# A change to a kernel

A Trainium2 kernel in raw Bass. Each change is traced through the code before it is run; then its result is given, and at the end why.

## The inputs

From the reference program:

~~~python
D_MODEL = 1024
BATCH = 1
SEQ = 1024
DEPTH = 2
CHUNK = 64
N_META = 16
DA_HEADS = 4
DA_HEAD_DIM = 64
DA_QK_W = DA_HEADS * 2 * DA_HEAD_DIM
DA_V_W = DA_HEADS * 2 * DA_HEAD_DIM
SW_HEADS = 8
SW_KV_HEADS = 2
SW_GROUP = SW_HEADS // SW_KV_HEADS
SW_HEAD_DIM = 64
SW_Q_W = SW_HEADS * SW_HEAD_DIM
SW_KV_W = SW_KV_HEADS * SW_HEAD_DIM
WINDOW = 128
WIN_CHUNKS = WINDOW // CHUNK
N_BUCKETS = 32
MAX_DISTANCE = 128
N_BIAS_HEADS = DA_HEADS + SW_HEADS
D_FF = ((8 * D_MODEL // 3 + 255) // 256) * 256
OFF_AK = DA_QK_W
OFF_AV = 2 * DA_QK_W
OFF_BQ = OFF_AV + DA_V_W
OFF_BK = OFF_BQ + SW_Q_W
OFF_BV = OFF_BK + SW_KV_W
OFF_GA = OFF_BV + SW_KV_W
OFF_GB = OFF_GA + D_MODEL
D_IN = OFF_GB + D_MODEL
ALPHA = (2 * DEPTH) ** 0.25
BETA = (8 * DEPTH) ** -0.25
LN_EPS = 1e-5
RMS_EPS = 1e-5
Q_BLOCK = 128
NEG_INF = -1e30
kernel_name = 'hybrid_diffattn_swa_sinks_streaming_encoder'
_drawn_inputs = setup_inputs
def setup_inputs(seed: int = 0) -> dict:
    key = jax.random.key(seed)
    ks = jax.random.split(key, 24)
    def nrm(k, shape, scale):
        return jax.random.normal(k, shape, jnp.float32) * scale
    return {
        'x': nrm(ks[0], (BATCH, SEQ, D_MODEL), 1.0),
        'meta_tokens': nrm(ks[1], (N_META, D_MODEL), 1.0),
        'ln_in_g': 1.0 + nrm(ks[2], (D_MODEL,), 0.05),
        'ln_in_b': nrm(ks[3], (D_MODEL,), 0.05),
        'rel_bias': nrm(ks[4], (N_BUCKETS, N_BIAS_HEADS), 0.5),
        'w_in': nrm(ks[5], (DEPTH, D_MODEL, D_IN), D_MODEL ** -0.5),
        'lambda_q1': nrm(ks[6], (DEPTH, DA_HEAD_DIM), 0.1),
        'lambda_k1': nrm(ks[7], (DEPTH, DA_HEAD_DIM), 0.1),
        'lambda_q2': nrm(ks[8], (DEPTH, DA_HEAD_DIM), 0.1),
        'lambda_k2': nrm(ks[9], (DEPTH, DA_HEAD_DIM), 0.1),
        'subln_g': 1.0 + nrm(ks[10], (DEPTH, 2 * DA_HEAD_DIM), 0.05),
        'sinks': nrm(ks[11], (DEPTH, SW_HEADS), 0.5),
        'w_proj_a': nrm(ks[12], (DEPTH, DA_V_W, D_MODEL), BETA * DA_V_W ** -0.5),
        'w_proj_b': nrm(ks[13], (DEPTH, SW_Q_W, D_MODEL), BETA * SW_Q_W ** -0.5),
        'w_out': nrm(ks[14], (DEPTH, D_MODEL, D_MODEL), BETA * D_MODEL ** -0.5),
        'ln1_g': 1.0 + nrm(ks[15], (DEPTH, D_MODEL), 0.05),
        'ln1_b': nrm(ks[16], (DEPTH, D_MODEL), 0.05),
        'w_ffn_in': nrm(ks[17], (DEPTH, D_MODEL, 2 * D_FF), D_MODEL ** -0.5),
        'w_ffn_out': nrm(ks[18], (DEPTH, D_FF, D_MODEL), BETA * D_FF ** -0.5),
        'ln2_g': 1.0 + nrm(ks[19], (DEPTH, D_MODEL), 0.05),
        'ln2_b': nrm(ks[20], (DEPTH, D_MODEL), 0.05),
    }
def setup_inputs(seed=0):
    import zlib
    import numpy as np
    out = dict(_drawn_inputs(seed))
    spreads = {}
    factors = {'meta_tokens': 2.742,
     'lambda_q1': 64.0,
     'lambda_k1': 8.0,
     'lambda_q2': 8.0,
     'lambda_k2': 8.0,
     'subln_g': 8.0,
     'sinks': 35.375}
    for name, (base, spread) in spreads.items():
        noise = np.random.default_rng([zlib.crc32(name.encode()), seed]).standard_normal(out[name].shape)
        drawn = base * np.exp(spread * noise) if base else spread * noise
        out[name] = __import__('jax').numpy.asarray(drawn.astype(out[name].dtype))
    for name, factor in factors.items():
        out[name] = (out[name] * factor).astype(out[name].dtype)
    return out
~~~

## The kernel

This version passes the check below. Parts that the changes do not touch are left out, as marked.

~~~python
import math
import numpy as np
import concourse.bass as bass
from concourse import mybir
F32 = mybir.dt.float32
F32R = mybir.dt.float32r
ALU = mybir.AluOpType
ACT = mybir.ActivationFunctionType
P = 128
DEPTH = 2
D = 1024
KT = D // P
META = 16
SEQ = 1024
TOK = META + SEQ
CHUNK = 64
DA_HEADS, SW_HEADS, SW_KV = 4, 8, 2
HD = 64
D_FF = 2816
FT = D_FF // P
FGROUPS = (8, 8, 6)
ALPHA = (2 * DEPTH) ** 0.25
LN_EPS = 1e-5
RMS_EPS = 1e-5
NEG = -1e30
N_BUCKETS, MAX_DISTANCE = 32, 128
N_BIAS = DA_HEADS + SW_HEADS
CH = [(0, 348), (348, 346), (694, 346)]
NCH = len(CH)
CW = 348
V_SLABS = 7
DA_SLABS = 8
SW_SLABS = 3
M_SLABS = 3 * KT
O_SLABS = KT
S_DA = V_SLABS
S_SW = S_DA + DA_SLABS
S_M = S_SW + SW_SLABS
S_O = S_M + M_SLABS
S_F = S_O + O_SLABS
SLABS = S_F + sum(2 * n + KT for n in FGROUPS)
TILES = 1 + SEQ // P
Q0 = [0] + [META + P * t for t in range(TILES - 1)]
NQ = [META] + [P] * (TILES - 1)
HEADS = DA_HEADS + SW_HEADS // SW_KV
BOFF = TOK - 1
BW = TOK + P
WOFF, WW = 2 * P + META, 3 * P + META
DCOL = TOK - P
SWD, SWF, SWD1, SWN, SWW = 64, 192, 208, 336, 352
SWP = 64
PC_LAM, PC_SUB, PC_SINK, PC_G1, PC_B1, PC_G2, PC_B2 = 0, 2, 3, 11, 19, 27, 35
NPAR = 43
class Lin:
    def __init__(self, c=0, t=()):
        self.c, self.t = c, tuple(t)
    def __add__(self, n):
        return Lin(self.c + n, self.t)
    def __mul__(self, n):
        return Lin(self.c * n, [(r, k * n) for r, k in self.t])
    def value(self):
        e = self.c
        for r, k in self.t:
            e = r * k + e
        return e
def at_least(n):
    return n.value() if isinstance(n, Lin) else n
def past(n):
    return at_least(n + 1)
class Groups:
    def __init__(self, n, beside):
        self.bank = [4 + i % 2 if i in beside else i % 6 for i in range(n)]
        self.total = [self.bank.count(b) for b in range(6)]
    def before(self, b, g):
        return self.bank[:g].count(b)
    def uses(self, L, b, g, per=0, reg=None):
        t = [(L, self.total[b])]
        if reg is not None:
            t.append((reg, self.before(b, g + per) - self.before(b, g)))
        return Lin(self.before(b, g), t)
    def at(self, L, g, per=0, reg=None):
        b = self.bank[g]
        assert reg is None or b == self.bank[g + per]
        count = Lin(g, [(L, len(self.bank))] + ([(reg, per)] if reg is not None else []))
        return count, b, self.uses(L, b, g, per, reg)
G_DA, G_M = 3 * S_DA, 3 * S_M
G_O = G_M + 12 * KT
G_F = G_O + 3 * O_SLABS
GR = Groups(3 * SLABS + 3 * KT, range(G_DA, G_M))
def is_da(hh):
    return hh < DA_HEADS
def p_cols(hh, i):
    if is_da(hh):
        return 0, Q0[i] + NQ[i]
    return (SWP + SWD, SWP + SWD + META) if i == 0 else (SWP + (SWD if i == 1 else 0), SWP + SWD1)
def blocks(hh, i):
    if is_da(hh):
        return [(0, META, 0, 0)] + [(META + P * j, P, 1 + j, 0) for j in range(i)]
    if i == 0:
        return [(SWP + SWD, META, 0, m) for m in range(2)]
    out = []
    for m in range(2):
        if i >= 2:
            out.append((0, P, i - 1, m))
        out += [(SWP + SWD, P, i, m), (SWP + SWF, META, 0, m)]
    return out
def batches(hh, i):
    return -(-len(blocks(hh, i)) // 4)
def runs(bl, b0):
    out = []
    for j in range(b0, min(b0 + 4, len(bl))):
        if out and out[-1][2] == bl[j][1]:
            out[-1][1] = j + 1
        else:
            out.append([j, j + 1, bl[j][1]])
    return out
TRB = [0]
# ... lines 118 to 120 left out
def term(reg, per):
    return [(reg, per)] if reg is not None else []
def slabn(L, s, per=0, reg=None):
    return Lin(s, [(L, SLABS)] + term(reg, per))
def tile(L, hh, i, reg=None):
    return Lin(TILES * hh + i, [(L, HEADS * TILES)] + term(reg, 2 * TILES))
def da_tile(L, hh, i, reg=None):
    return Lin(TILES * hh + i, [(L, DA_HEADS * TILES)] + term(reg, 2 * TILES))
def sw_tile(L, hh, i):
    return Lin(TILES * (hh - DA_HEADS) + i, [(L, (HEADS - DA_HEADS) * TILES)])
def trs(L, hh, i, reg=None):
    return Lin(TRB[TILES * hh + i], [(L, TRB[-1])] + term(reg, TRB[2 * TILES]))
def tpar(hh, i):
    return (TILES * hh + i) % 2
def steps(hhs):
    return [(hh, i) for hh in hhs for i in range(TILES)]
def fill(hh, i):
    if is_da(hh):
        return [divmod(i - 1, NCH)] if 1 <= i <= 6 else []
    return [(0, (i - 1) // 2)] if hh < HEADS - 1 and i in (1, 3, 5) else []
def fill_slab(hh):
    return S_DA + 2 * hh if is_da(hh) else S_SW + hh - DA_HEADS
def fill_group(L, hh, so, c, reg):
    return GR.at(L, 3 * (fill_slab(hh) + so) + c, 12 if reg is not None else 0, reg)
def ln_steps():
    return [(c if c < NCH else None, c - 1 if c else None) for c in range(NCH + 1)]
def bucket_onehot():
    half, exact = N_BUCKETS // 2, N_BUCKETS // 4
    d = np.arange(BW) - BOFF
    n = np.abs(d)
    large = exact + (np.log(np.maximum(n, 1).astype(np.float32) / np.float32(exact))
                     / np.float32(math.log(MAX_DISTANCE / exact)) * np.float32(half - exact)).astype(np.int32)
    b = np.where(d > 0, half, 0) + np.where(n < exact, n, np.minimum(large, half - 1))
    return (np.arange(N_BUCKETS)[:, None] == b[None, :]).astype(np.float32)
def build(nc, xT, wst, par, lnin, lamv, table, onehot, eye, outT):
    def sem(name):
        return nc.alloc_semaphore(name)
    top = [2176]
    def place(name, shape, dt=F32, at=None):
        o = top[0] if at is None else at
        end = o + -(-4 * int(np.prod(shape[1:])) // 32) * 32
        if at is None:
            top[0] = end
        return nc.alloc_sbuf_tensor_at(name, shape, dt, offset=o), end
# ... lines 165 to 171 left out
    pr, o = place("pr", [P, 2, 2, TOK], at=o)
    aT, o = place("aT", [P, 2, TILES, P], at=o)
    osb, o = place("osb", [P, P], at=o)
    junk, o = place("junk", [P, P], at=o)
# ... lines 176 to 185 left out
    T, _ = place("T", [P, 2, TOK])
# ... lines 187 to 191 left out
    parb, _ = place("parb", [P, DEPTH, NPAR])
    cur, _ = place("cur", [P, NPAR])
    lng, _ = place("lng", [P, 2 * KT])
    stat, _ = place("stat", [P, 2, 16])
# ... lines 196 to 198 left out
    SQ, STD, RSTD, HALF = 0, 4 * CW, 5 * CW, 3 * CW
    scb = [nc.alloc_psum_tensor(f"scores{m}", [P, 2 * 512], F32) for m in range(2)]
    bank = [scb[b // 2][:, 512 * (b % 2):512 * (b % 2) + 512] for b in range(4)]
    bank += [nc.alloc_psum_tensor(f"bank{i}", [P, 512], F32)[:, :] for i in range(4, 8)]
    TB, OB = bank[6], bank[7]
    brows = nc.dram_tensor("brows", [N_BIAS, BW], F32, kind="Internal").ap()
    drep = nc.dram_tensor("drep", [DA_HEADS, P, BW], F32, kind="Internal").ap()
    wrep = nc.dram_tensor("wrep", [SW_HEADS, P, WW], F32, kind="Internal").ap()
# ... lines 207 to 214 left out
    exp_ready, sink_exp, den_ready, recip_ready, coef_ready, half_ready, a_ready = (
        sem("exp_ready"), sem("sink_exp"), sem("den_ready"), sem("recip_ready"), sem("coef_ready"),
        sem("half_ready"), sem("a_ready"))
    tr_ready, tr_evac, av_ready, sq_o, ms_ready, rms_ready, o_ready, ot_ready, ot_evac = (
        sem("tr_ready"), sem("tr_evac"), sem("av_ready"), sem("sq_o"), sem("ms_ready"), sem("rms_ready"),
        sem("o_ready"), sem("ot_ready"), sem("ot_evac"))
    at_clear, pad_ready, cur_ready = sem("at_clear"), sem("pad_ready"), sem("cur_ready")
    ghi_ready, g_ready, merged = sem("ghi_ready"), sem("g_ready"), sem("merged")
# ... lines 223 to 233 left out
    BACC = 1 + NCH * KT
    MACC = 1 + NCH * (KT - 1)
# ... lines 236 to 238 left out
    def _(sp):
        for dst, src in ((ident, eye), (parb, par), (lng, lnin), (tab, table), (oh, onehot)):
            sp.dma_start(dst[:], src).then_inc(par_landed, 16)
        sp.dma_start(lamb[:], lamv.partition_broadcast(P)).then_inc(par_landed, 16)
        for c0, cw in CH:
# ... lines 244 to 254 left out
        with sp.Fori(0, DEPTH * SLABS // 2 - 1) as i:
            for j in range(2):
                sp.wait_ge(wlo_ready, at_least(Lin(1 + j, [(i, 2)])))
                sp.dma_start(wraw[:, j], wst[bass.ds(i * 2 + (2 + j), 1)].rearrange("a p k m -> p (a k) m")) \
                    .then_inc(raw_landed[j], 16)
        sp.wait_ge(wlo_ready, at_least(DEPTH * SLABS - 1))
# ... lines 261 to 265 left out
    def _(pe):
        X, G = (xhi, xlo), (ghi, glo)
        for primed in (group_ready, scores_ready, tr_ready, ot_ready):
            pe.sem_inc(primed, 1)
        def group(src, k0, nk, slot, c, g):
            _, b, uses = g
            c0, cw = CH[c]
            pe.wait_ge(bank_free[b], past(uses))
            hi, lo = src
            for k in range(k0, k0 + nk):
                for n, (w, x) in enumerate(((whi, hi), (whi, lo), (wlo, hi))):
                    mm = pe.matmul(bank[b][:, 0:cw], w[:, slot, k], x[:, k, c0:c0 + cw],
                                   start=(k == k0 and n == 0), stop=(k == k0 + nk - 1 and n == 2))
            mm.then_inc(group_ready, 1)
        def layer_norm(n):
            for c, d in ln_steps():
# ... lines 282 to 288 left out
                if d is not None:
                    c0, cw = CH[d]
                    pe.wait_ge(sqsum, at_least(n * 21 + 7 * (d + 1)))
                    if d:
                        pe.wait_ge(std_ready, at_least(n * 3 + d))
                    pe.matmul(TB[:, 0:cw], ones[:, :], acc[:, c0:c0 + cw], start=True, stop=True) \
                        .then_inc(var_ready, 1)
        def scores(L, hh, i, reg):
            q0, nq, qp = Q0[i], NQ[i], hh % 2
            t = tile(L, hh, i, reg)
            kp = qp if is_da(hh) else 0
            for m in range(2):
                rows = slice(HD * m, HD * m + HD)
                q = Q[rows, qp, q0:q0 + nq]
                if t.c or m:
                    pe.wait_ge(scores_used, past(t * 2 + (m - 1)))
                    if i == 0:
                        pe.sem_inc(pe_waits, 1)
                if is_da(hh):
                    for k0 in range(0, q0 + nq, 512):
                        kw = min(512, q0 + nq - k0)
                        if k0 < 1024:
                            dst = bank[2 * m + k0 // 512][0:nq, 0:kw]
                        else:
                            if m == 0:
                                pe.wait_ge(o_ready, past(t + (-1)))
                            else:
                                pe.wait_ge(scores_ready, past(t * 2 + 1))
                            dst = OB[0:nq, 256 + META * m:256 + META * m + kw]
                        mm = pe.matmul(dst, q, K[rows, kp, k0:k0 + kw], start=True, stop=True)
                elif i == 0:
                    mm = pe.matmul(bank[2 * m][0:nq, SWD:SWD + META], q, K[rows, kp, 0:META], start=True, stop=True)
                else:
                    prev = CHUNK if i >= 2 else 0
                    pe.matmul(bank[2 * m][:, SWD - prev:SWD + P], q, K[rows, kp, q0 - prev:q0 + P],
                              start=True, stop=True)
                    mm = pe.matmul(bank[2 * m][:, SWF:SWF + META], q, K[rows, kp, 0:META], start=True, stop=True)
                mm.then_inc(scores_ready, 1)
        def out_transpose(L, hh, i, reg):
            nq = NQ[i]
            pe.wait_ge(o_ready, past(tile(L, hh, i, reg) + 1))
            if i == 0:
                pe.sem_inc(pe_waits, 1)
            pe.transpose(TB[:, 0:nq], osb[0:nq, :], ident[0:nq, 0:nq]).then_inc(ot_ready, 1)
        def transposes(L, hh, i, reg):
            t, nq, par = tile(L, hh, i, reg), NQ[i], tpar(hh, i)
            bl, tr = blocks(hh, i), trs(L, hh, i, reg)
            pe.wait_ge(a_ready, at_least(t + 1))
            if not is_da(hh) and i >= 2:
                pe.wait_ge(pad_ready, at_least(Lin(1, [(L, 1)])))
            pe.wait_ge(ot_evac, past(t))
            if i == 0:
                pe.sem_inc(pe_waits, 1)
            for b0 in range(0, len(bl), 4):
                if b0:
                    pe.wait_ge(tr_evac, at_least(tr + b0 // 4))
                for j, (col, nk, _, m) in enumerate(bl[b0:b0 + 4]):
                    mm = pe.transpose(TB[0:nk, P * j:P * j + nq], pr[0:nq, par, m, col:col + nk],
                                      ident[0:nq, 0:nq])
                mm.then_inc(tr_ready, 1)
        def values(L, hh, i, reg):
            t, nq, par = tile(L, hh, i, reg), NQ[i], tpar(hh, i)
            bl = blocks(hh, i)
            pe.wait_ge(tr_evac, at_least(trs(L, hh, i, reg) + batches(hh, i)))
            pe.wait_ge(o_ready, past(t))
            pe.sem_inc(pe_waits, 1)
            if is_da(hh):
                if i == TILES - 2:
                    pe.wait_ge(scores_used, past(t * 2 + 4))
                    pe.sem_inc(pe_waits, 1)
                if i == 0:
                    pe.wait_ge(at_clear, at_least(Lin(1, [(L, 1)])))
                    pe.sem_inc(pe_waits, 1)
                for j, (_, nk, vt, _) in enumerate(bl):
                    v = V[0:nk, vt, bass.ds(reg * (2 * P) + P * hh, P)]
                    mm = pe.matmul(OB[:, 0:P], aT[0:nk, par, j, :], v, start=(j == 0), stop=(j == len(bl) - 1))
            else:
                per = len(bl) // 2
                for j, (_, nk, vt, m) in enumerate(bl):
                    mm = pe.matmul(OB[0:nq, HD * m:HD * m + HD], aT[0:nk, par, j, 0:nq],
                                   V[0:nk, vt, 4 * P + HD * m:4 * P + HD * m + HD],
                                   start=(j % per == 0), stop=(j % per == per - 1))
            mm.then_inc(av_ready, 1)
        def attention(L, hhs, reg):
            st = steps(hhs)
            for n in range(-1, len(st) + 1):
                if n + 1 < len(st):
                    hh, i = st[n + 1]
                    if i == 0:
                        for b in (4, 5):
                            pe.wait_ge(bank_free[b], past(GR.uses(L, b, 3 * fill_slab(hh), 12 if reg is not None else 0, reg)))
                            pe.sem_inc(pe_waits, 1)
                    scores(L, hh, i, reg)
                if 0 <= n < len(st):
                    hh, i = st[n]
                    for so, c in fill(hh, i):
                        s = fill_slab(hh) + so
                        if c == 0:
                            pe.wait_ge(wlo_ready, at_least(slabn(L, s, 4, reg) + 1))
                        group(X, 0, KT, s % 2, c, fill_group(L, hh, so, c, reg))
                if n >= 1:
                    out_transpose(L, *st[n - 1], reg)
                if 0 <= n < len(st):
                    transposes(L, *st[n], reg)
                    values(L, *st[n], reg)
        pe.wait_ge(par_landed, 96)
        for j, (c0, cw) in enumerate(((0, 512), (512, 512), (1024, BW - 1024))):
            mm = pe.matmul(bank[j][0:N_BIAS, 0:cw], tab[:, :], oh[:, c0:c0 + cw], start=True, stop=True)
        mm.then_inc(brow_psum, 1)
        pe.wait_ge(brow_ready, 1)
        pe.wait_ge(cst_ready, 3)
        layer_norm(Lin(0))
        with pe.Fori(0, DEPTH) as L:
            for s in range(V_SLABS):
                pe.wait_ge(wlo_ready, at_least(slabn(L, s) + 1))
                for c in range(NCH):
                    if s == 0:
                        pe.wait_ge(x_ready, at_least(Lin(8 * c + 8, [(L, 48)])))
                    group(X, 0, KT, s % 2, c, GR.at(L, 3 * s + c))
                if 1 <= s <= 5:
                    v = s - 1
                    for c in range(NCH):
                        _, b, uses = GR.at(L, 3 * v + c)
                        pe.wait_ge(bank_free[b], past(uses + 1))
                    for b in range(3):
                        if b != 1:
                            pe.wait_ge(vtr_used, past(Lin(3 * v + max(b - 1, 0), [(L, 15)])))
                        for j in range(4 * b, min(4 * b + 4, TILES)):
                            mm = pe.transpose(bank[6 + b % 2][0:NQ[j], P * (j - 4 * b):P * (j - 4 * b) + P],
                                              pr[:, 0, 0, Q0[j]:Q0[j] + NQ[j]], ident[:, :])
                        mm.then_inc(vtr_ready, 1)
            for b in range(4):
# ... lines 421 to 470 left out
    def _(act):
        def split_hi(sn, slot, rawn):
            act.wait_ge(raw_landed[slot], at_least(rawn))
            act.activation(whi[:, slot], wraw[:, slot], ACT.Copy).then_inc(whi_ready, 1)
        def next_hi(L, s, g, per=0, reg=None):
            act.wait_ge(group_ready, past(g[0]))
            split_hi(slabn(L, s + 1, per, reg), (s + 1) % 2,
                     Lin(16 * ((s + 1) // 2 + 1), [(L, 8 * SLABS)] + term(reg, 8 * per)))
        def evac(g, dst, c, func=ACT.Copy, scale=1.0):
            count, b, _ = g
            act.wait_ge(group_ready, past(count + 1))
            act.activation(dst, bank[b][:, 0:CH[c][1]], func, scale=scale).then_inc(bank_free[b], 1)
        def layer_norm(n, gb, k0):
            for c, d in ln_steps():
# ... lines 485 to 493 left out
                if d is not None:
                    c0, cw = CH[d]
                    act.wait_ge(var_ready, at_least(n * 3 + (d + 1)))
                    if d:
                        act.wait_ge(rstd_ready, at_least(n * 3 + d))
                    act.activation(scr[:, STD:STD + cw], TB[:, 0:cw], ACT.Sqrt, bias=cst[:, 1:2]) \
                        .then_inc(std_ready, 1)
                    for k in range(KT):
                        act.wait_ge(xn_ready, at_least(n * 24 + (8 * d + k + 1)))
                        act.activation(y[:, k, c0:c0 + cw], y[:, k, c0:c0 + cw], ACT.Identity,
                                       bias=gb[:, k0 + KT + k:k0 + KT + k + 1],
                                       scale=gb[:, k0 + k:k0 + k + 1]).then_inc(xf_ready, 1)
        def load_bias(buf, h):
            for p0, c0, c1 in ((0, 0, TOK - CHUNK), (CHUNK, TOK - CHUNK, TOK)):
                src = bass.AP(tensor=drep.tensor, offset=h * (P * BW) + (p0 * (BW - 1) + BOFF - DCOL + c0),
                              ap=[[BW - 1, P - p0], [1, c1 - c0]])
                act.dma_start(T[p0:P, buf, c0:c1], src).then_inc(bias_landed[buf], 16)
        def load_window_bias(j):
            for p0, p1, c0, w, d0 in ((0, CHUNK, 0, CHUNK, -CHUNK),
                                      (0, P, SWD, CHUNK, 0), (CHUNK, P, SWD + CHUNK, CHUNK, CHUNK),
                                      (0, P, SWF, META, -(META + P)),
                                      (0, P, SWD1, CHUNK, 0), (CHUNK, P, SWD1 + CHUNK, CHUNK, CHUNK),
                                      (0, P, SWN, META, -META)):
                src = bass.AP(tensor=wrep.tensor, offset=P * WW * j + p0 * (WW - 1) + WOFF + d0,
                              ap=[[WW - 1, p1 - p0], [4 * P * WW, 2], [1, w]])
                act.dma_start(swb[p0:p1, j % 2, :, c0:c0 + w], src).then_inc(sbias_landed[j % 2], 16)
        def exps(L, hh, i, reg):
            t, par, nq = tile(L, hh, i, reg), tpar(hh, i), NQ[i]
            c0, c1 = p_cols(hh, i)
            act.wait_ge(nmx_ready, at_least(t + 1))
            for m in range(2):
                nmx = stat[0:nq, par, 2 + m:3 + m]
                act.activation(pr[0:nq, par, m, c0:c1], pr[0:nq, par, m, c0:c1], ACT.Exp, bias=nmx,
                               accum_out=stat[0:nq, par, 4 + m:5 + m]).then_inc(exp_ready, 1)
                if not is_da(hh):
                    sink = PC_SINK + hh - DA_HEADS + 4 * m
                    act.activation(stat[0:nq, par, 6 + m:7 + m], cur[0:nq, sink:sink + 1], ACT.Exp,
                                   bias=nmx).then_inc(sink_exp, 1)
        def attention(L, hhs, reg):
            st = steps(hhs)
            for n in range(-1, len(st) + 1):
                if n + 1 < len(st) and st[n + 1][1] == 0:
                    hh = st[n + 1][0]
                    act.wait_ge(scores_used, past(tile(L, hh, 0, reg) * 2))
                    if is_da(hh):
                        load_bias((hh + 1) % 2, reg * 2 + 1 if hh == 0 else reg * (-2) + 2)
                    elif hh < HEADS - 1:
                        load_window_bias(hh + 1 - DA_HEADS)
                if n >= 1 and is_da(st[n - 1][0]):
                    hh, i = st[n - 1]
                    par, nq = tpar(hh, i), NQ[i]
                    act.wait_ge(av_ready, at_least(tile(L, hh, i, reg) + 1))
                    act.activation(junk[0:nq, :], OB[0:nq, 0:P], ACT.Square,
                                   accum_out=stat[0:nq, par, 10:11]).then_inc(sq_o, 1)
                if n + 1 < len(st):
                    exps(L, *st[n + 1], reg)
                if 0 <= n < len(st):
                    hh, i = st[n]
                    for so, c in fill(hh, i):
                        s, nxt = fill_slab(hh) + so, hh + 1
                        g = fill_group(L, hh, so, c, reg)
                        c0, cw = CH[c]
                        if c == 0:
                            next_hi(L, s, g, 4, reg)
                            act.wait_ge(scores_ready, past(tile(L, hh, 0, reg) * 2))
                        evac(g, (Q, K)[so][:, nxt % 2, c0:c0 + cw], c, scale=(0.125, 1.0)[so])
                if n >= 1:
                    hh, i = st[n - 1]
                    q0, nq = Q0[i], NQ[i]
                    act.wait_ge(ot_ready, past(tile(L, hh, i, reg) + 1))
                    if is_da(hh):
                        dst = y[:, bass.ds(reg * 2 + hh, 1), q0:q0 + nq].rearrange("p a q -> p (a q)")
                        act.activation(dst, TB[:, 0:nq], ACT.Copy, scale=cur[:, PC_SUB:PC_SUB + 1]) \
                            .then_inc(ot_evac, 1)
                    else:
                        act.activation(y[:, hh, q0:q0 + nq], TB[:, 0:nq], ACT.Copy).then_inc(ot_evac, 1)
                if 0 <= n < len(st):
                    hh, i = st[n]
                    t, par, nq = tile(L, hh, i, reg), tpar(hh, i), NQ[i]
                    bl, tr = blocks(hh, i), trs(L, hh, i, reg)
                    if n >= 2:
                        act.wait_ge(av_ready, at_least(t + (-1)))
                    for b0 in range(0, len(bl), 4):
                        act.wait_ge(tr_ready, past(tr + (b0 // 4 + 1)))
                        for a0, a1, nk in runs(bl, b0):
                            src = TB[0:nk, P * (a0 - b0):P * (a1 - b0)].rearrange("p (b q) -> p b q", q=P)
                            ins = act.activation(aT[0:nk, par, a0:a1, 0:nq], src[:, :, 0:nq], ACT.Copy)
                        ins.then_inc(tr_evac, 1)
        for primed in (*bank_free, ot_evac):
            act.sem_inc(primed, 1)
        act.wait_ge(lam_sum, 2 * DEPTH)
        act.activation(lams[:, :, :], lams[:, :, :], ACT.Exp).then_inc(lam_exp, 1)
        split_hi(Lin(0), 0, 16)
        act.wait_ge(mask_ready, 2)
        act.wait_ge(rep_landed, 16 * N_BIAS)
        load_bias(0, 0)
        act.wait_ge(cst_ready, 3)
        act.wait_ge(par_landed, 96)
        layer_norm(Lin(0), lng, 0)
        with act.Fori(0, DEPTH) as L:
            act.wait_ge(scores_used, past(Lin(0, [(L, 2 * HEADS * TILES)])))
            load_window_bias(0)
            for s in range(V_SLABS):
                next_hi(L, s, GR.at(L, 3 * s))
                for c in range(NCH):
                    c0, cw = CH[c]
                    g = GR.at(L, 3 * s + c)
                    if s < 5:
                        if c == 0 and s:
                            act.wait_ge(vtr_ready, at_least(Lin(3 * s, [(L, 15)])))
                        evac(g, pr[:, 0, 0, c0:c0 + cw], c)
                    else:
                        evac(g, (Q, K)[s - 5][:, 0, c0:c0 + cw], c, scale=(0.125, 1.0)[s - 5])
            act.wait_ge(cur_ready, at_least(Lin(1, [(L, 1)])))
            with act.Fori(0, DA_HEADS // 2) as h:
# ... lines 609 to 619 left out
            with act.Fori(0, O_SLABS // 2) as m:
                for r in range(2):
                    next_hi(L, S_O + r, GR.at(L, G_O + 3 * r, 6, m), 2, m)
            layer_norm(Lin(1, [(L, 2)]), cur, PC_G1)
            s, g, hs = S_F, G_F, 0
            for n in FGROUPS:
# ... lines 626 to 635 left out
                s, g = s + KT, g + 3 * KT
            layer_norm(Lin(2, [(L, 2)]), cur, PC_G2)
    @block.vector
    def _(dve):
# ... lines 640 to 659 left out
        def output(L, hh, i, reg):
            t, par, nq = tile(L, hh, i, reg), tpar(hh, i), NQ[i]
            dve.wait_ge(ot_ready, past(t))
            if is_da(hh):
                dve.wait_ge(rms_ready, at_least(da_tile(L, hh, i, reg) + 1))
                dve.tensor_scalar(osb[0:nq, :], OB[0:nq, 0:P], stat[0:nq, par, 12:13], None, ALU.mult) \
                    .then_inc(o_ready, 1)
            else:
                dve.wait_ge(av_ready, at_least(t + 1))
                dve.tensor_copy(osb[0:nq, :], OB[0:nq, 0:P]).then_inc(o_ready, 1)
        def combine(L, hh, i, reg):
            t, par, nq = tile(L, hh, i, reg), tpar(hh, i), NQ[i]
            c0, c1 = p_cols(hh, i)
            st = lambda a, b: stat[0:nq, par, a:b]
            p = [pr[0:nq, par, m, c0:c1] for m in range(2)]
            dve.wait_ge(exp_ready, at_least(t * 2 + 2))
            if not is_da(hh):
                s = sw_tile(L, hh, i)
                dve.wait_ge(sink_exp, at_least(s * 2 + 2))
                dve.tensor_tensor(st(4, 6), st(4, 6), st(6, 8), ALU.add).then_inc(den_ready, 1)
                dve.wait_ge(den_ready, at_least(s + 1))
            dve.reciprocal(st(8, 10), st(4, 6)).then_inc(recip_ready, 1)
            dve.wait_ge(recip_ready, at_least(t + 1))
            if is_da(hh):
                d = da_tile(L, hh, i, reg)
                dve.tensor_tensor(st(8, 10), st(8, 10), cur[0:nq, PC_LAM:PC_LAM + 2], ALU.mult).then_inc(coef_ready, 1)
                dve.wait_ge(coef_ready, at_least(d + 1))
                dve.tensor_scalar(p[0], p[0], st(8, 9), None, ALU.mult).then_inc(half_ready, 1)
                dve.wait_ge(half_ready, at_least(d + 1))
                dve.scalar_tensor_tensor(out=p[0], in0=p[1], scalar=st(9, 10), in1=p[0], op0=ALU.mult,
                                         op1=ALU.add).then_inc(a_ready, 1)
            else:
                dve.tensor_scalar(p[0], p[0], st(8, 9), None, ALU.mult)
                dve.tensor_scalar(p[1], p[1], st(9, 10), None, ALU.mult).then_inc(a_ready, 1)
        def score_tile(L, hh, i, reg, prev):
            t, par, nq, q0 = tile(L, hh, i, reg), tpar(hh, i), NQ[i], Q0[i]
            dve.wait_ge(tr_ready, past(trs(L, *(prev or (hh, i)), reg)))
            if i == 0 and is_da(hh):
                dve.wait_ge(bias_landed[hh], at_least(Lin(32, [(L, 64), (reg, 32)])))
            elif i == 0:
                dve.wait_ge(sbias_landed[hh % 2], at_least(Lin(112 * ((hh - DA_HEADS) // 2 + 1), [(L, 224)])))
            for m in range(2):
                dve.wait_ge(scores_ready, past(t * 2 + (m + 1)))
                dve.sem_inc(dve_waits, 1)
                if is_da(hh):
                    w, b0 = q0 + nq, DCOL - q0
                    bias = lambda a, b: T[0:nq, hh % 2, b0 + a:b0 + b]
                    first = min(w, 1024)
                    last = w <= 1024
                    mx = stat[0:nq, par, m:m + 1]
                    ins = dve.tensor_tensor_reduce(pr[0:nq, par, m, 0:first], scb[m][0:nq, 0:first], bias(0, first),
                                                   1.0, -3.0e38, ALU.add, ALU.max,
                                                   mx if last else stat[0:nq, par, 14 + m:15 + m])
                    if not last:
                        ins.then_inc(part_max, 1)
                        if m == 0:
                            dve.wait_ge(scores_ready, past(t * 2 + 2))
                            dve.sem_inc(dve_waits, 1)
                        dve.wait_ge(part_max, at_least(Lin(2 * hh + m + 1, [(L, 2 * DA_HEADS), (reg, 4)])))
                        dve.sem_inc(dve_waits, 1)
                        ins = dve.tensor_tensor_reduce(pr[0:nq, par, m, first:w],
                                                       OB[0:nq, 256 + META * m:256 + META * m + w - first],
                                                       bias(first, w), 1.0, stat[0:nq, par, 14 + m:15 + m],
                                                       ALU.add, ALU.max, mx)
                else:
                    sink = PC_SINK + hh - DA_HEADS + 4 * m
                    c0, c1 = p_cols(hh, i)
                    b0 = SWD1 if i == 1 else c0 - SWP
                    ins = dve.tensor_tensor_reduce(pr[0:nq, par, m, c0:c1], scb[m][0:nq, c0 - SWP:c1 - SWP],
                                                   swb[0:nq, hh % 2, m, b0:b0 + c1 - c0], 1.0,
                                                   cur[0:nq, sink:sink + 1], ALU.add, ALU.max,
                                                   stat[0:nq, par, m:m + 1])
                ins.then_inc(scores_used, 1)
            dve.wait_ge(scores_used, past(t * 2 + 2))
            dve.tensor_scalar(stat[0:nq, par, 2:4], stat[0:nq, par, 0:2], -1.0, None, ALU.mult).then_inc(nmx_ready, 1)
        def attention(L, hhs, reg):
            st = steps(hhs)
            for n in range(-1, len(st) + 1):
                if n >= 1:
                    output(L, *st[n - 1], reg)
                if 0 <= n < len(st):
                    combine(L, *st[n], reg)
                if n + 1 < len(st):
                    score_tile(L, *st[n + 1], reg, st[n] if n >= 0 else None)
        for primed in (hhi_ready, scores_used, o_ready, vtr_used):
            dve.sem_inc(primed, 1)
        dve.memset(ones[:, :], 1.0 / D).then_inc(cst_ready, 1)
        dve.memset(cst[:, 0:1], -0.5).then_inc(cst_ready, 1)
        dve.memset(cst[:, 1:2], LN_EPS).then_inc(cst_ready, 1)
        dve.wait_ge(par_landed, 96)
        for l in range(DEPTH):
            for a in range(2):
                dve.tensor_tensor_reduce(lamj[:, :], lamb[:, l, 2 * a, :], lamb[:, l, 2 * a + 1, :], 1.0, 0.0,
                                         ALU.mult, ALU.add, lams[:, l, a:a + 1]).then_inc(lam_sum, 1)
                dve.wait_ge(lam_sum, 2 * l + a + 1)
        dve.wait_ge(lam_exp, 1)
        for l in range(DEPTH):
            lam_init = 0.8 - 0.6 * math.exp(-0.3 * l)
            dve.memset(parb[:, l, PC_LAM:PC_LAM + 1], 1.0)
            dve.tensor_tensor(parb[:, l, PC_LAM + 1:PC_LAM + 2], lams[:, l, 1:2], lams[:, l, 0:1], ALU.subtract) \
                .then_inc(lam_ready, 1)
            dve.wait_ge(lam_ready, 3 * l + 1)
            dve.tensor_scalar(parb[:, l, PC_LAM + 1:PC_LAM + 2], parb[:, l, PC_LAM + 1:PC_LAM + 2], -lam_init, None,
                              ALU.add).then_inc(lam_ready, 1)
            dve.tensor_scalar(parb[:, l, PC_SUB:PC_SUB + 1], parb[:, l, PC_SUB:PC_SUB + 1], 1.0 - lam_init, None,
                              ALU.mult).then_inc(lam_ready, 1)
        dve.wait_ge(brow_psum, 1)
        for j, (c0, cw) in enumerate(((0, 512), (512, 512), (1024, BW - 1024))):
            ins = dve.tensor_copy(brow[:, c0:c0 + cw], bank[j][0:N_BIAS, 0:cw])
        ins.then_inc(brow_ready, 1)
        layer_norm(Lin(0))
        with dve.Fori(0, DEPTH) as L:
            for v in range(5):
                for b in range(3):
                    dve.wait_ge(vtr_ready, at_least(Lin(3 * v + b + 1, [(L, 15)])))
                    src = bank[6 + b % 2]
                    j0, j1 = 4 * b, min(4 * b + 4, TILES)
                    if b == 0:
                        dve.tensor_copy(V[0:META, 0, P * v:P * v + P], src[0:META, 0:P])
                        j0 = 1
                    dve.tensor_copy(V[:, j0:j1, P * v:P * v + P],
                                    src[:, P * (j0 - 4 * b):P * (j1 - 4 * b)].rearrange("p (t e) -> p t e", e=P)) \
                        .then_inc(vtr_used, 1)
            dve.wait_ge(cur_ready, at_least(Lin(1, [(L, 1)])))
# ... lines 784 to 786 left out
            attention(L, range(DA_HEADS, HEADS), None)
            dve.wait_ge(ot_evac, past(Lin(HEADS * TILES, [(L, HEADS * TILES)])))
            for c, (c0, cw) in enumerate(CH):
                for k in range(KT):
# ... lines 791 to 812 left out
            with dve.Fori(0, O_SLABS // 2) as m:
                for r in range(2):
                    for c, (c0, cw) in enumerate(CH):
                        count, b, uses = GR.at(L, G_O + 3 * r + c, 6, m)
                        yk, hk, lk = (z[:, bass.ds(m * 2 + r, 1), c0:c0 + cw].rearrange("p a q -> p (a q)")
                                      for z in (y, xhi, xlo))
                        dve.wait_ge(group_ready, past(count + 1))
# ... lines 820 to 826 left out
            for n in FGROUPS:
                with dve.Fori(0, n) as t:
                    dve.wait_ge(h_ready, past(Lin(3 * hs, [(L, 3 * FT), (t, 3)])))
                    for c, (c0, cw) in enumerate(CH):
# ... lines 831 to 836 left out
                        dve.wait_ge(bank_free[b], past(uses + 1))
                        dve.tensor_copy(ghi[:, bass.ds(t, 1), c0:c0 + cw].rearrange("p a q -> p (a q)"), hf) \
                            .then_inc(hhi_ready, 1)
                s, g, hs = s + 2 * n, g + 6 * n, hs + n
                with dve.Fori(0, KT // 2) as m:
                    for r in range(2):
                        for c, (c0, cw) in enumerate(CH):
                            count, b, _ = GR.at(L, g + 3 * r + c, 6, m)
                            yk = y[:, bass.ds(m * 2 + r, 1), c0:c0 + cw].rearrange("p a q -> p (a q)")
                            dve.wait_ge(group_ready, past(count + 1))
                            dve.scalar_tensor_tensor(out=yk, in0=yk, scalar=ALPHA if hs == n else 1.0,
                                                     in1=bank[b][:, 0:cw], op0=ALU.mult,
                                                     op1=ALU.add).then_inc(bank_free[b], 1)
# ... lines 850 to 852 left out
    def _(pool):
        def split_lo(sn, slot):
            pool.wait_ge(whi_ready, at_least(sn + 1))
            pool.tensor_tensor(wlo[:, slot], wraw[:, slot], whi[:, slot].bitcast(F32), ALU.subtract) \
                .then_inc(wlo_ready, 1)
        def next_lo(L, s, per=0, reg=None):
            split_lo(slabn(L, s + 1, per, reg), (s + 1) % 2)
        def clear_acc(n):
            if n.t:
                pool.wait_ge(var_ready, at_least(n * 3))
                pool.sem_inc(pool_waits, 1)
            pool.memset(acc[:, :], 0.0).then_inc(acc_done, 1)
        def add_y(n, src, e, c, per=0, reg=None):
            c0, cw = CH[c]
            prev = n * BACC + (1 + e)
            pool.wait_ge(acc_done, at_least(Lin(prev.c, prev.t + tuple(term(reg, per)))))
            pool.tensor_tensor(acc[:, c0:c0 + cw], acc[:, c0:c0 + cw], src, ALU.add).then_inc(acc_done, 1)
        def layer_norm(n):
            for c, d in ln_steps():
                if c is not None:
                    c0, cw = CH[c]
                    pool.wait_ge(mean_ready, at_least(n * 3 + (c + 1)))
                    for k in range(1, KT):
# ... lines 876 to 878 left out
                        if k > 1:
                            pool.wait_ge(sqsum, at_least(n * 21 + (7 * c + k - 1)))
                        pool.tensor_tensor(acc[:, c0:c0 + cw], slot(e - 1) if k == 1 else acc[:, c0:c0 + cw], slot(e),
                                           ALU.add).then_inc(sqsum, 1)
                if d is not None:
# ... lines 884 to 888 left out
        def attention(L, hhs, reg):
            st = steps(hhs)
            for n in range(-1, len(st) + 1):
                if n >= 1 and is_da(st[n - 1][0]):
                    hh, i = st[n - 1]
                    par, nq, d = tpar(hh, i), NQ[i], da_tile(L, hh, i, reg)
                    pool.wait_ge(sq_o, at_least(d + 1))
                    pool.sem_inc(pool_waits, 1)
                    pool.tensor_scalar(stat[0:nq, par, 11:12], stat[0:nq, par, 10:11], 1.0 / P, RMS_EPS, ALU.mult,
                                       ALU.add).then_inc(ms_ready, 1)
                    pool.wait_ge(ms_ready, at_least(d + 1))
                    pool.tensor_tensor(stat[0:nq, par, 12:13], stat[0:nq, par, 11:12], cst[0:nq, 0:1], ALU.pow) \
                        .then_inc(rms_ready, 1)
                if 0 <= n < len(st):
                    hh, i = st[n]
                    for so, c in fill(hh, i):
                        if c == 0:
                            next_lo(L, fill_slab(hh) + so, 4, reg)
# ... lines 907 to 920 left out
        with pool.Fori(0, DEPTH) as L:
            pool.tensor_copy(cur[:, :], parb[:, bass.ds(L, 1), :].rearrange("p a n -> p (a n)")).then_inc(cur_ready, 1)
            for s in range(V_SLABS):
                next_lo(L, s)
                if s == 0:
                    pool.memset(aT[0:META, :, 0, :], 0.0).then_inc(at_clear, 1)
            with pool.Fori(0, DA_HEADS // 2) as h:
                attention(L, (0, 1), h)
            pool.wait_ge(tr_ready, past(Lin(TRB[DA_HEADS * TILES], [(L, TRB[-1])])))
            pool.sem_inc(pool_waits, 1)
            pool.memset(pr[:, :, :, 0:SWP], 0.0).then_inc(pad_ready, 1)
# ... lines 932 to 981 left out
def _tiles(w):
    k, m = w.shape
    return w.reshape(k // P, P, m // P, P).transpose(2, 1, 0, 3)
# ... lines 985 to 1014 left out
def kernel(x, meta_tokens, ln_in_g, ln_in_b, rel_bias, w_in, lambda_q1, lambda_k1, lambda_q2, lambda_k2,
# ... lines 1016 to 1038 left out
    aps = {k: nc.dram_tensor(k, v.shape, mybir.dt.from_np(v.dtype), kind="ExternalInput").ap()
           for k, v in arrays.items()}
    outT = nc.dram_tensor("outT", (P, KT, SEQ), F32, kind="ExternalOutput").ap()
# ... lines 1042 to 1046 left out
~~~

## The check

Each version is built for the chip and then run in the instruction-level simulator with its race detector on. The run must end, and the outputs must be finite and agree with the reference within bounds. A version can fail by a data race, a semaphore race, a deadlock, NaN or inf, wrong values, a read of memory that it has not written, or a refusal by the build. The simulator fills memory that was never written with NaN and refuses most reads of bytes that still belong to an earlier tile. The race detector takes semaphore waits and drains, with what follows from them, as order. Queue order serves between TensorE's matmuls and transposes, except in the row-tile case below; on another engine it does not order a compute instruction's write after an earlier compute instruction's read, whatever the distance. It also counts as data races, when nothing orders them, two engines on one PSUM bank and 32-partition quadrant, reads included; two matmuls from different row tiles of one tiling mode into one bank and quadrant; and two Pool instructions in which different Q7 cores both read or both write the same 16 partitions, the cores being counted from each operand's start partition. A wait on an engine's compute instruction covers its earlier compute instructions. Most reads of SBUF or PSUM bytes last written under another tensor's name are refused, padding included.

## Change 1, to the kernel above

~~~diff
--- before.py
+++ after.py
@@ -324,19 +324,20 @@
                               start=True, stop=True)
                     mm = pe.matmul(bank[2 * m][:, SWF:SWF + META], q, K[rows, kp, 0:META], start=True, stop=True)
                 mm.then_inc(scores_ready, 1)
-        def out_transpose(L, hh, i, reg):
+        def out_transpose(L, hh, i, reg, batches_before):
             nq = NQ[i]
+            pe.wait_ge(tr_evac, at_least(batches_before))
             pe.wait_ge(o_ready, past(tile(L, hh, i, reg) + 1))
             if i == 0:
                 pe.sem_inc(pe_waits, 1)
             pe.transpose(TB[:, 0:nq], osb[0:nq, :], ident[0:nq, 0:nq]).then_inc(ot_ready, 1)
-        def transposes(L, hh, i, reg):
+        def transposes(L, hh, i, reg, first):
             t, nq, par = tile(L, hh, i, reg), NQ[i], tpar(hh, i)
             bl, tr = blocks(hh, i), trs(L, hh, i, reg)
             pe.wait_ge(a_ready, at_least(t + 1))
             if not is_da(hh) and i >= 2:
                 pe.wait_ge(pad_ready, at_least(Lin(1, [(L, 1)])))
-            pe.wait_ge(ot_evac, past(t))
+            pe.wait_ge(ot_evac, past(t if first else t + (-1)))
             if i == 0:
                 pe.sem_inc(pe_waits, 1)
             for b0 in range(0, len(bl), 4):
@@ -386,10 +387,12 @@
                         if c == 0:
                             pe.wait_ge(wlo_ready, at_least(slabn(L, s, 4, reg) + 1))
                         group(X, 0, KT, s % 2, c, fill_group(L, hh, so, c, reg))
+                if 0 <= n < len(st):
+                    transposes(L, *st[n], reg, n == 0)
                 if n >= 1:
-                    out_transpose(L, *st[n - 1], reg)
+                    last = st[min(n, len(st) - 1)]
+                    out_transpose(L, *st[n - 1], reg, trs(L, *last, reg) + batches(*last))
                 if 0 <= n < len(st):
-                    transposes(L, *st[n], reg)
                     values(L, *st[n], reg)
         pe.wait_ge(par_landed, 96)
         for j, (c0, cw) in enumerate(((0, 512), (512, 512), (1024, BW - 1024))):
@@ -545,6 +548,28 @@
                     act.wait_ge(av_ready, at_least(tile(L, hh, i, reg) + 1))
                     act.activation(junk[0:nq, :], OB[0:nq, 0:P], ACT.Square,
                                    accum_out=stat[0:nq, par, 10:11]).then_inc(sq_o, 1)
+                if 0 <= n < len(st):
+                    hh, i = st[n]
+                    t, par, nq = tile(L, hh, i, reg), tpar(hh, i), NQ[i]
+                    bl, tr = blocks(hh, i), trs(L, hh, i, reg)
+                    if n >= 2:
+                        act.wait_ge(av_ready, at_least(t + (-1)))
+                    for b0 in range(0, len(bl), 4):
+                        act.wait_ge(tr_ready, past(tr + (b0 // 4 + 1)))
+                        for a0, a1, nk in runs(bl, b0):
+                            src = TB[0:nk, P * (a0 - b0):P * (a1 - b0)].rearrange("p (b q) -> p b q", q=P)
+                            ins = act.activation(aT[0:nk, par, a0:a1, 0:nq], src[:, :, 0:nq], ACT.Copy)
+                        ins.then_inc(tr_evac, 1)
+                if n >= 1:
+                    hh, i = st[n - 1]
+                    q0, nq = Q0[i], NQ[i]
+                    act.wait_ge(ot_ready, past(tile(L, hh, i, reg) + 1))
+                    if is_da(hh):
+                        dst = y[:, bass.ds(reg * 2 + hh, 1), q0:q0 + nq].rearrange("p a q -> p (a q)")
+                        act.activation(dst, TB[:, 0:nq], ACT.Copy, scale=cur[:, PC_SUB:PC_SUB + 1]) \
+                            .then_inc(ot_evac, 1)
+                    else:
+                        act.activation(y[:, hh, q0:q0 + nq], TB[:, 0:nq], ACT.Copy).then_inc(ot_evac, 1)
                 if n + 1 < len(st):
                     exps(L, *st[n + 1], reg)
                 if 0 <= n < len(st):
@@ -557,28 +582,6 @@
                             next_hi(L, s, g, 4, reg)
                             act.wait_ge(scores_ready, past(tile(L, hh, 0, reg) * 2))
                         evac(g, (Q, K)[so][:, nxt % 2, c0:c0 + cw], c, scale=(0.125, 1.0)[so])
-                if n >= 1:
-                    hh, i = st[n - 1]
-                    q0, nq = Q0[i], NQ[i]
-                    act.wait_ge(ot_ready, past(tile(L, hh, i, reg) + 1))
-                    if is_da(hh):
-                        dst = y[:, bass.ds(reg * 2 + hh, 1), q0:q0 + nq].rearrange("p a q -> p (a q)")
-                        act.activation(dst, TB[:, 0:nq], ACT.Copy, scale=cur[:, PC_SUB:PC_SUB + 1]) \
-                            .then_inc(ot_evac, 1)
-                    else:
-                        act.activation(y[:, hh, q0:q0 + nq], TB[:, 0:nq], ACT.Copy).then_inc(ot_evac, 1)
-                if 0 <= n < len(st):
-                    hh, i = st[n]
-                    t, par, nq = tile(L, hh, i, reg), tpar(hh, i), NQ[i]
-                    bl, tr = blocks(hh, i), trs(L, hh, i, reg)
-                    if n >= 2:
-                        act.wait_ge(av_ready, at_least(t + (-1)))
-                    for b0 in range(0, len(bl), 4):
-                        act.wait_ge(tr_ready, past(tr + (b0 // 4 + 1)))
-                        for a0, a1, nk in runs(bl, b0):
-                            src = TB[0:nk, P * (a0 - b0):P * (a1 - b0)].rearrange("p (b q) -> p b q", q=P)
-                            ins = act.activation(aT[0:nk, par, a0:a1, 0:nq], src[:, :, 0:nq], ACT.Copy)
-                        ins.then_inc(tr_evac, 1)
         for primed in (*bank_free, ot_evac):
             act.sem_inc(primed, 1)
         act.wait_ge(lam_sum, 2 * DEPTH)
@@ -735,10 +738,10 @@
         def attention(L, hhs, reg):
             st = steps(hhs)
             for n in range(-1, len(st) + 1):
+                if 0 <= n < len(st):
+                    combine(L, *st[n], reg)
                 if n >= 1:
                     output(L, *st[n - 1], reg)
-                if 0 <= n < len(st):
-                    combine(L, *st[n], reg)
                 if n + 1 < len(st):
                     score_tile(L, *st[n + 1], reg, st[n] if n >= 0 else None)
         for primed in (hhi_ready, scores_used, o_ready, vtr_used):
~~~

### Trace

1. Hunks, in order.
 - PE `out_transpose`: new argument, new wait on `tr_evac`; touches TB (bank 6), `osb`.
 - PE `transposes`: `ot_evac` threshold becomes `past(t if first else t + (-1))`.
 - PE `attention`: at step n, `transposes(n)` now precedes `out_transpose(n-1)`; `values(n)` stays last.
 - ACT `attention`: the `tr_evac` copies (aT) come straight after the Square, then the `ot_evac` copy (y), then `exps(n+1)`, then the fill evacuation. The old block is removed.
 - DVE `attention`: `combine(n)` now precedes `output(n-1)`.

2. New `ot_evac` threshold. `ot_evac` is primed with 1. Number tiles from 0 in the first attention call.
 - n=0: `first`, `past(0)` = 1, met by the prime.
 - n=1: `past(0)` = 1, met. No out_transpose has yet been issued in this call, so none is owed.
 - n=2: `past(1)` = 2, so tile 0 has been evacuated. `out_transpose(0)` was issued at n=1, just before, so that is the needed count.
 - Middle, n=5: `past(4)` = 5, tiles 0..3; `out_transpose(3)` was at n=4.
 - The next call (t=18 after 18 DA tiles): `first` gives `past(18)` = 19, all 18, the last one having been transposed at n=18 of the previous call.
 Keeping the old `past(t)` would have asked for tile n-1, which is now transposed later. The `t-1` is exactly the matching count.

3. TB overwritten while ACT still reads it? The writers are PE `transposes(n)` and `out_transpose(n-1)`; ACT reads both.
 - `out_transpose(n-1)` after `transposes(n)`: it waits `trs(n) + batches(n)` on `tr_evac`. That semaphore is unprimed and rises once per batch, so every batch of tile n is copied. For i=8 a DA tile has 9 blocks, 3 batches, and the count covers the third.
 - `transposes(n+1)` after `out_transpose(n-1)`: the wait of step 2 covers the copy of tile n-1.
 - `transposes(1)` after `transposes(0)`, with no out_transpose between: `values(0)` sits between on PE and waits `trs + batches` for tile 0.
 - At n=len, `last = st[min(n, len(st) - 1)]` names the last tile, whose count was already reached. No unreachable threshold.
 In the loop over h, `trs(..., reg)` adds `(reg, TRB[2 * TILES])`, the same expression that `values` uses. Matching counts leave no unsynchronised TB access.

4. ACT's order must match PE's, or they block each other. PE at step n signals `tr_ready` (tile n), then `ot_ready` (tile n-1). ACT now waits `tr_ready`, then `past(t+1)` on `ot_ready` with t = n-1, i.e. n+1 against prime 1 plus n out_transposes. The order agrees. PE's multi-batch loop waits `tr_evac` between batches, and ACT is in that block at the time.

5. Does ACT now block before something PE needs? `transposes(n)` follows PE's `scores(n+1)` and the fill of step n, while ACT's `exps(n+1)` and the fill evacuation come after the copies.
 - `scores(n+1)` waits `scores_used` for tile n, made by DVE `score_tile(n)` at step n-1.
 - The fill group waits `bank_free` of 4 or 5, used alternately by the DA/SW slabs. Fill i=3 reuses the bank of fill i=1, evacuated in ACT step 1. The SW fills at i=1,3,5 are further apart.
 - `wlo_ready` for the slab at i=4 comes from `next_hi` in ACT step i=1 and Pool `next_lo` there. For the next head's i=1 it comes from step i=4 of a DA head, or step i=1 of a window head.
 - `i == 0` waits for all fills of the previous head, the last evacuated at i=6 (DA) or 5 (SW); inside a call this wait is issued in PE step i=8 of the previous head, and for a call's first head at n=-1.
 Every need lies in an earlier ACT step, so no cycle through the fills.

6. DVE's swap: cycle through `combine(n)`? It waits `exp_ready` of tile n, from `exps(n)` in ACT step n-1, now behind the ot copy of tile n-2 there. That copy needs `out_transpose(n-2)` in PE step n-1, which needs `output(n-2)` in DVE step n-1, behind `combine(n-1)`, which needs `exps(n-1)` in ACT step n-2. The chain goes strictly back to `exps(0)` at n=-1, which needs only `nmx_ready`. It terminates.

7. The tight place is i=8, where `scores(n+1)` puts 16 columns in OB (`k0` = 1024) and waits `o_ready` `past(t + (-1))`, i.e. `output(n-1)`.
 - `output(n-1)` now follows `combine(n)`, hence `exps(n)`, ACT step n-1; that needs PE step n-1 only, ahead of `scores(n+1)` in PE step n.
 - It also needs `rms_ready`, from Pool after the Square of tile n-1, which is first in ACT step n, before the tr copies. `av_ready` of n-1 comes from PE step n-1.
 - `values(n)` with i=7 waits `scores_used` `past(t*2+4)`, from `score_tile(n+1)`. DVE reaches it after `combine(n)` and `output(n-1)`; neither waits on anything PE issues after `scores(n+1)`.
 Had the Square been moved behind the tr copies, ACT would wait on PE and PE on `output(n-1)`; it was left in front.

8. Orders that the swap drops. `a_ready(n)` used to cover `output(n-1)`. Who relied on it? `values(n)` overwrites OB and waits `o_ready` `past(t)` itself. `out_transpose(n-1)` waits `past(t+1)` = n+1, n outputs, itself. `osb` reuse: `output` waits `ot_ready` `past(t)`, the earlier transposes. All three hold an explicit wait.

9. `aT` reuse. The copies of tile n write the parity that `values(n-2)` read. The moved block keeps `if n >= 2: act.wait_ge(av_ready, at_least(t + (-1)))`, covering tiles through n-2. For n=0 and 1 of a later call, ACT has already taken `ot_ready` of the previous call's last tile, and that PE transpose follows its `values`. The Pool clear of `aT` precedes on Pool the `next_lo` for later V slabs, whose groups ACT has waited for.

10. `pr` and `stat`. `score_tile(n+1)` overwrites the parity of n-1 after `tr_ready` `past(trs(n))`, all batches before tile n; those transposes waited `a_ready(n-1)`, covering `combine(n-1)`'s reads of pr and of columns 8:10. `exps(n+1)` waits `nmx_ready`, later than that on DVE, before writing columns 4:6. The Square and RMS columns 10..12 are disjoint, and `output` still waits `rms_ready`.

11. PSUM banks. On bank 7, the Square reads before Pool's chain and `output`; the score tail in OB is written after `output(n-1)` and read before `values(n)` by the wait in step 7. The Trainium skill says that any two engines on one bank and quadrant collide, reads included; here semaphores separate them. TB transposes all start at partition 0 on input, so no two row tiles meet. Matmuls complete in program order by the skill's TensorE page, so `ot_ready` and `tr_ready` counts cover earlier ones.

12. End of the calls. At n=len, DVE has only `output`, PE only `out_transpose`, ACT the Square and the ot copy: the same tail as before, so DVE's later `ot_evac` wait for all `HEADS * TILES` is still reached. Operands of the moved instructions are unchanged. `kernel`, `layer_norm` and `weight_stream` are partly unseen, but nothing printed of their interface with attention changes.

13. Weighing. No fault found. The riskiest new access is the write of TB by `out_transpose(n-1)` right after `transposes(n)`, closed by `pe.wait_ge(tr_evac, at_least(batches_before))`; the next tile's write is closed by `past(t + (-1))`. The forecast is that the version passes.

Verdict before the run: it passes the check (chance of passing: 91 in 100).

### Result

The version failed with a data race.

~~~text
PsumBankConflict: PSUM bank conflict (core 0): PE WRITE(bank6) and the earlier Activation READ(bank6) both use PSUM bank 6, partitions 0-31, and nothing orders them: the earlier instruction is Activation instruction #738 and engine PE is only synchronized with Activation instructions through #737.
Prior Instruction I-7455 : ACT Activation wait:S[ot_ready]>=R[Activation_tmp_7435] out=[dt.float32@y_65_set+8064:[[8320, 128], [1, 128]]] in=[dt.float32@bank6_set:[[512, 128], [1, 128]], 0, 1, 0] func=ActivationFunctionType.Copy  update:S[ot_evac]++1
Current Instruction I-3752 :  PE Matmult wait:S[o_ready]>=R[PE_tmp_3749] out=[dt.float32@bank6_set:[[512, 128], [1, 128]]] in=[dt.float32@ident_73_set:[[128, 128], [1, 128]], dt.float32@osb_58_set:[[128, 128], [1, 128]]] start_tensor_calc=True stop_tensor_calc=True is_transpose=True tile_size=(128, 128) tile_position=(0, 0)  update:S[ot_ready]++1
~~~

## Trying a fix

The message sets PE's write of bank 6, a 128-column transpose of `osb` from `out_transpose`, against ACT's `ot_evac` copy, #738; PE is synchronized only through #737. The copy's offset 8064 = 7*1040 + 784, with `Q0[7]` = 784, is head 7, tile 7, so the write belongs to tile 8, the call's last. At `n == len(st)` no `transposes` precedes `out_transpose`, so its `past(t + (-1))` wait is missing. `batches_before` counts only the last tile's batches, which ACT copies before tile 7's `ot_evac` copy. In the DA heads `o_ready` covers that copy through the Square and `rms_ready`; the window heads have no Square. The change's reordering of `out_transpose` behind `transposes` set it off. A repair must make PE wait for every earlier `ot_evac`; inside `out_transpose` it serves both kinds of tail.

~~~diff
--- before.py
+++ after.py
@@ -328,4 +328,5 @@
             nq = NQ[i]
             pe.wait_ge(tr_evac, at_least(batches_before))
+            pe.wait_ge(ot_evac, past(tile(L, hh, i, reg)))
             pe.wait_ge(o_ready, past(tile(L, hh, i, reg) + 1))
             if i == 0:
~~~

With the prime of 1, `past(t)` asks for the copies of tiles 0 to t-1, so the last transpose waits for tile t-1's copy. Inside a call `transposes` has already waited for this count, so only the tail gains an order. ACT's awaited copy needs the preceding `out_transpose` alone, hence no cycle; the copy of tile t follows this transpose, hence no semaphore race. The remaining risk is a fault hidden later, in the second layer or after attention. Chance of passing: 90 in 100.

The patched version passed the check.

The pass confirms that the tail of the window heads was the gap. The wait cures it and undoes no part of the change; inside a call it repeats a count that PE has already waited for, and in the DA tail `o_ready` already gave the order. The forecast's "needs the preceding `out_transpose` alone" is false: in ACT's queue the last tile's `aT` copies come first, fed by `transposes`. PE issues both earlier, so no cycle follows. The patched version was not run on a chip.

## Why change 1 failed

The deciding rule, in the check and the Trainium skill's PSUM page, is that two engines on one bank and quadrant must be ordered, reads included. Before the change, `transposes` of the last tile waited `past(t)` on `ot_evac`, which covered the copy. On a chip an overlap can raise `PSUM_COLLISION` and spoil the read; `values` and DVE's copy intervene, so whether they overlap is not shown.

The trace in hindsight. Step 3 went wrong. It tried three orders of TB writes: `out_transpose(n-1)` after `transposes(n)`, `transposes(n+1)` after `out_transpose(n-1)`, and `transposes(1)` after `transposes(0)`. It did not try `out_transpose` after `out_transpose`. At n = len it checked that the threshold is reachable ("No unreachable threshold"), not that the wait still protects anything, so its "Matching counts leave no unsynchronised TB access" is false.

Step 12's "the same tail as before" holds for which stages run in the last trip, but not for the waits that order them: step 2 had itself noted the `ot_evac` threshold lowered by one. With tiles counted from 0, the final two PE trips show `past(len-2)` as the last `ot_evac` wait, which covers tiles 0 to len-3. Following `output`'s non-DA branch would have led, through `av_ready` and `values`, to ACT's `tr_evac` of the last tile, which precedes the copy.

Step 11's "here semaphores separate them" speaks of bank 7 and does not hold for bank 6. Step 13's closing line covers the next `transposes`, which the last trip lacks.

To carry over. When a software-pipelined loop is reordered and a wait's threshold is lowered, list the buffer's writers in the epilogue trip too, and check which wait covers the last reader when the stage holding the old wait is absent. Do it for each branch (here DA and sliding-window), as one may be covered by another engine's chain.
